# A change to a kernel

A Trainium2 kernel in raw Bass for eight cores. Each change is traced through the code before it is run; then its result is given, and at the end why.

## The inputs

From the reference program:

~~~python
D_MODEL = 1024
BATCH = 1
SEQ = 1024
DEPTH = 1
N_MEM = 256
MLSTM_HEADS = 4
MLSTM_HEAD_DIM = D_MODEL // 8
SB_HEADS = 4
SB_HEAD_DIM = D_MODEL // 16
MEM_HEADS = 4
MEM_HEAD_DIM = D_MODEL // 16
D_MLSTM = MLSTM_HEADS * MLSTM_HEAD_DIM
D_SB = SB_HEADS * SB_HEAD_DIM
D_MEMX = MEM_HEADS * MEM_HEAD_DIM
D_MIX = D_MLSTM + D_SB + D_MEMX
CONV_WIDTH = 4
CHUNK = 128
Q_BLOCK = 128
EPS = 1e-6
SPLIT_SIZES = (D_MLSTM,) * 5 + (MLSTM_HEADS, MLSTM_HEADS) + (D_SB,) * 4 + (D_MEMX,) * 2
D_IN = sum(SPLIT_SIZES)
kernel_name = "hybrid_mlstm_stickbreak_memxattn_layer"
_drawn_inputs = setup_inputs
def setup_inputs(seed: int = 0) -> dict:
    key = jax.random.key(seed)
    ks = jax.random.split(key, 16)
    f32 = jnp.float32
    nrm = lambda k, s: jax.random.normal(k, s, f32)
    return {
        "x": nrm(ks[0], (BATCH, SEQ, D_MODEL)),
        "mem": nrm(ks[1], (BATCH, N_MEM, D_MODEL)),
        "g_pre": 1.0 + 0.05 * nrm(ks[2], (D_MODEL,)),
        "w_in": nrm(ks[3], (D_MODEL, D_IN)) * D_MODEL ** -0.5,
        "conv_w": nrm(ks[4], (CONV_WIDTH, 2 * D_MLSTM)) * CONV_WIDTH ** -0.5,
        "conv_b": 0.01 * nrm(ks[5], (2 * D_MLSTM,)),
        "i_bias": 0.1 * nrm(ks[6], (MLSTM_HEADS,)),
        "f_bias": jnp.linspace(3.0, 6.0, MLSTM_HEADS, dtype=f32) + 0.1 * nrm(ks[7], (MLSTM_HEADS,)),
        "g_mlstm_head": 1.0 + 0.05 * nrm(ks[8], (D_MLSTM,)),
        "g_sb_head": 1.0 + 0.05 * nrm(ks[9], (D_SB,)),
        "g_mem_head": 1.0 + 0.05 * nrm(ks[10], (D_MEMX,)),
        "g_mem": 1.0 + 0.05 * nrm(ks[11], (D_MODEL,)),
        "w_mem_kv": nrm(ks[12], (D_MODEL, 2 * D_MEMX)) * D_MODEL ** -0.5,
        "w_out": nrm(ks[13], (D_MIX, D_MODEL)) * D_MIX ** -0.5,
        "g_post": 1.0 + 0.05 * nrm(ks[14], (D_MODEL,)),
    }
def setup_inputs(seed=0):
    import zlib
    import numpy as np
    out = dict(_drawn_inputs(seed))
    spreads = {}
    factors = {'conv_b': 21.575,
     'i_bias': 200.0,
     'g_mlstm_head': 15.199,
     'g_sb_head': 4.649,
     'g_mem_head': 4.639,
     'g_mem': 3.259}
    for name, (base, spread) in spreads.items():
        noise = np.random.default_rng([zlib.crc32(name.encode()), seed]).standard_normal(out[name].shape)
        drawn = base * np.exp(spread * noise) if base else spread * noise
        out[name] = __import__('jax').numpy.asarray(drawn.astype(out[name].dtype))
    for name, factor in factors.items():
        out[name] = (out[name] * factor).astype(out[name].dtype)
    return out
~~~

## The kernel

This version passes the check below. Parts that the changes do not touch are left out, as marked.

~~~python
from contextlib import ExitStack
import concourse.bass as bass
from concourse import mybir
ALU = mybir.AluOpType
ACT = mybir.ActivationFunctionType
AX_X = mybir.AxisListType.X
F32 = mybir.dt.float32
F32R = mybir.dt.float32r
BF16 = mybir.dt.bfloat16
NCORES = 8
P = 128
S = 1024
D = 1024
KT = D // P
NT = S // P
OWN = NT - 1
PRIOR = S - P
HALF = 512
# ... lines 19 to 21 left out
DA = 64
# ... lines 23 to 28 left out
C_QM, C_KM, C_VM, C_OM, C_ZM, C_IF = 0, 512, 1024, 1536, 2048, 2560
C_QS, C_KS, C_VS, C_ZS, C_QC, C_ZC = 2568, 2824, 3080, 3336, 3592, 3848
PT_CW, PT_CB, PT_GPRE, PT_GMEM, PT_GHEAD, N_PT = 0, 32, 40, 48, 56, 64
PW = 256
GW = 2 * H
VSW = PW + GW
HOME = {"k_s": "S0", "mem_k": "S1", "mem_v": "S2", "v_s": "T", "k_m0": "S1", "q_s": "S2", "q_c": "S0", "q_m0": "S2",
        "v_m0": "S0", "k_m1": "S1", "q_m1": "S2", "z_c": "K", "z_s": "T", "v_m1": "S0", "o_m0": "S2", "z_m0": "K",
        "o_m1": "T", "z_m1": "S1", "out2": "S2", "out3": "K", "out0": "H0", "out1": "H1"}
PANELS = list(HOME)
PANEL_COL = {"k_s": C_KS, "q_s": C_QS, "q_c": C_QC, "k_m0": C_KM, "k_m1": C_KM + PW, "q_m0": C_QM, "q_m1": C_QM + PW,
             "z_s": C_ZS, "z_c": C_ZC, "v_m0": C_VM, "v_m1": C_VM + PW, "o_m0": C_OM, "o_m1": C_OM + PW,
             "z_m0": C_ZM, "z_m1": C_ZM + PW}
IN_PANELS = list(PANEL_COL)
# ... lines 43 to 53 stand in the diff
BANK |= {"q_m2": 0, "q_m3": 1, "k_m20": 2, "k_m21": 3, "z_sc": 0, "k_m30": 2, "k_m31": 3}
BANK |= {f"v_m1_{OWN}": 1, "oz0": 0}
BANK |= {f"v_m1_{t}": (1, 2, 3)[t % 3] for t in range(OWN)}
BANK |= {"oz1": 0, "out_b": 3, "out_a": 2}
GROUPS = list(BANK)
G = {name: n for n, name in enumerate(GROUPS)}
X_PARTS = [(0, slice(0, HALF)), (0, slice(HALF, S))] + [(k, slice(0, S)) for k in range(1, KT)]
WARM_UP = 24
LOW = 2 * KT
WEIGHTS_STAY = [(0, i, k) for k in range(KT) for i in range(2)] + [(1, 0, k) for k in range(KT)]
WEIGHTS_MOVE = [(i, 0, k) for k in range(KT) for i in range(2)] + [(0, 1, k) for k in range(KT)]
# ... lines 65 to 67 left out
def hybrid_block(nc, x, x_t, gate_in, mem, mem_t, params, w_in, w_vs, w_mem, w_out, g_post, out):
    with ExitStack() as ctx:
        def sem(name):
            return ctx.enter_context(nc.semaphore(name))
        at = {"next": -(-nc.sbuf_base // 64) * 64}
        size = {F32: 4, F32R: 4, BF16: 2}
        def region(nbytes):
# ... lines 75 to 77 left out
            return {"at": base, "end": at["next"], "base": base}
        def place(reg, name, shape, dt=F32):
# ... lines 80 to 84 left out
            assert reg["at"] <= reg["end"], name
            return t
        def again(reg, skip=0):
            return {"at": reg["base"] + skip, "end": reg["end"]}
# ... lines 89 to 91 left out
        r_kst, r_t, r_k = region(2 * PANEL), region(2 * KT * VSW * 4), region(H * S * 4)
        r_v = [region(NT * 2 * VW * 4) for _ in range(2)]
        r_bc = region(S * 4)
        r_c = {"at": at["next"], "end": nc.sbuf_top}
# ... lines 96 to 105 left out
        panel_at("VS", r_t, "wvs", VSW)
        panel_at("T", r_t, "wt")
        panel_at("K", r_kst, "wk")
        def home_of(name):
            return "VS" if name == "v_s" else HOME[name]
        def w_part(name, i):
            home = home_of(name)
            if home[0] == "H":
                n = int(home[1])
                return ht[:, i, :, PW * n:PW * n + PW]
            return (w_hi_of, w_lo_of)[i][home][:, :, :]
        def w_raw(name):
            home = home_of(name)
            if home[0] == "H":
                n = int(home[1])
                return x_raw[:, :, PW * n:PW * n + PW]
            return w_raw_of[home][:, :, :]
# ... lines 123 to 129 left out
        xr_45 = place(again(r_k), "xr_45", [P, 2, D])
        k_s = place(again(r_k, 2 * S * 4), "k_s", [P, 2, S])
# ... lines 132 to 135 left out
        v_m = [place(again(r_v[p]), f"v_m_{p}", [P, NT, 2, VW]) for p in range(2)]
        xr_67 = place(again(r_v[0]), "xr_67", [P, 2, D])
        mraw = place(again(r_v[1]), "mraw", [P, 2, D])
        v_s = place(again(r_v[1]), "v_s", [P, NT, H * DA])
# ... lines 140 to 148 left out
        r_q["end"] = r_c["at"]
# ... lines 150 to 153 left out
        r_kv["end"] = r_c["at"]
# ... lines 155 to 160 left out
        r_n["end"] = r_c["at"]
# ... lines 162 to 169 left out
        r_os["end"] = r_c["at"]
# ... lines 171 to 173 left out
        r_gate["end"] = r_c["at"]
        q = again(r_gate)
        q_c = place(q, "q_c", [P, 2, P])
        tri = place(q, "tri", [P, 2, P])
        mrow = place(q, "mrow", [H, 2, P])
        gt = place(q, "gt", [P, NT, 2 * H])
        lf, fabs = (place(q, name, [P, NT, H]) for name in ("lf", "fabs"))
        gate_par = place(q, "gate_par", [P, NT + 2 * H])
        ok, gbias = gate_par[:, 0:NT], gate_par[:, NT:NT + 2 * H]
        okneg = place(q, "okneg", [P, NT])
# ... lines 184 to 187 left out
        r_sq["end"] = r_c["at"]
# ... lines 189 to 194 left out
        la = place(r_c, "la", [P, NT, H])
        mm = place(r_c, "mm", [P, 2, H])
        cols = place(r_c, "cols", [P, NT + 2, H])
        lf_behind = cols[:, 0:OWN, :]
        onec = place(r_c, "onec", [P, 1])
        ssx = place(r_c, "ssx", [P, NT + 2])
        rsx = place(r_c, "rsx", [P, NT + 2])
# ... lines 202 to 208 left out
        ss8, ss4 = means[:, 0:2 * H], means[:, 2 * H:3 * H]
        sso = place(r_c, "sso", [P, 2])
        rso = place(r_c, "rso", [P, 1])
        ps = ctx.enter_context(nc.psum_tensor("ps", [P, 8 * HALF], F32))
        def bank(b, n=HALF, off=0, parts=P):
# ... lines 214 to 226 stand in the diff
        kc_copied, ks_copied, kc_scaled, ks_scaled, ks_high, ks_lowed = (sem(n) for n in (
            "kc_copied", "ks_copied", "kc_scaled", "ks_scaled", "ks_high", "ks_lowed"))
        ks_moved = [sem(f"ks_moved{h}") for h in range(H)]
# ... lines 230 to 236 stand in the diff
            "ct_done", "cols_log", "cols_ready", "dm_masked", "d_ready"))
        mem_scores_done, mx_ready, p_ready = sem("mem_scores_done"), sem("mx_ready"), sem("p_ready")
        p_turned, pct_ready, mem_sums_done = (sem(n) for n in ("p_turned", "pct_ready", "mem_sums_done"))
        z_done, k_ready, b_ready, a_ready, t_done, t_copied, av_done, os_ready = (sem(n) for n in (
            "z_done", "k_ready", "b_ready", "a_ready", "t_done", "t_copied", "av_done", "os_ready"))
        cv_scaled, cv_first, cv_sum, cv_sig, cv_out = (sem(n) for n in (
            "cv_scaled", "cv_first", "cv_sum", "cv_sig", "cv_out"))
        zsc_sig, y_sc = sem("zsc_sig"), sem("y_sc")
        ones_set = sem("ones_set")
        v_ready = [sem(f"v_ready{p}") for p in range(2)]
        kt_done, kw_ready, kv_done = sem("kt_done"), sem("kw_ready"), sem("kv_done")
        st_done, sd_ready, n_done, ns_first, cst_ready, inter_done, ns_done = (sem(n) for n in (
            "st_done", "sd_ready", "n_done", "ns_first", "cst_ready", "inter_done", "ns_done"))
        oz_sig, z_gated, g_done, y_m = (sem(n) for n in ("oz_sig", "z_gated", "g_done", "y_m"))
        yt_done, yt_high, yt_low = sem("yt_done"), sem("yt_high"), sem("yt_low")
        out_squared, res_ready = sem("out_squared"), sem("res_ready")
        self_act, self_dve, self_pool = sem("self_act"), sem("self_dve"), sem("self_pool")
# ... lines 254 to 260 left out
        def release_of(name):
            return bank_free[BANK[name]], sum(BANK[n] == BANK[name] for n in GROUPS[:G[name] + 1])
# ... lines 263 to 266 left out
        def conv_no(kind, a):
            return CONV.index((kind, a)) + 1
# ... lines 269 to 277 left out
        def _(sp):
            x3 = x.rearrange("(t p) d -> p t d", p=P)
            mem3 = mem.rearrange("(t p) d -> p t d", p=P)
            fetched = []
            def panel(name, after=()):
                assert name == PANELS[len(fetched)], name
                before = [n for n in fetched if HOME[n] == HOME[name]]
# ... lines 285 to 300 stand in the diff
            sp.wait_ge(pj_done, G["k_s11"] + 1)
            sp.dma_start(xr_03[:, :, :], x3[:, 0:4, :]).then_inc(s_x[2], 16)
            sp.dma_start(gate_par[:, :], gate_in).then_inc(s_gate, 16)
            panel("k_m0")
            panel("q_s")
            sp.wait_ge(sq_act, 5)
            sp.wait_ge(sq_dve, 5)
            panel("q_c")
            for h in range(H):
                sp.wait_ge(ks_lowed, h + 1)
                sp.dma_start(head_part(k_stack, h + 1)[:, h, :].bitcast(F32),
                             head_part(ks_low, h)[:, h // 2, :].bitcast(F32)).then_inc(ks_moved[h], 16)
            panel("q_m0")
            panel("v_m0")
            panel("k_m1")
            panel("q_m1")
            sp.wait_ge(z_done, H)
            panel("z_c")
            sp.wait_ge(av_done, H)
            panel("z_s")
            panel("v_m1")
# ... lines 322 to 325 left out
            sp.wait_ge(kv_done, len(ROUNDS))
            sp.wait_ge(n_done, 1)
            sp.dma_start(x_own[:, :], x[PRIOR:S, :]).then_inc(s_end, 16)
            sp.dma_start(gpost[:, :], bass.AP(g_post.tensor, 0, [[0, P], [1, D]])).then_inc(s_end, 16)
            panel("out2")
            panel("out3")
            sp.wait_ge(pj_done, G["v_m1_1"] + 1)
            panel("out0")
            sp.wait_ge(pj_done, G["v_m1_3"] + 1)
            panel("out1")
            for half in range(2):
                sp.wait_ge(res_ready, half + 1)
                cs = slice(HALF * half, HALF * half + HALF)
                sp.dma_start(out[:, cs], result[:, cs]).then_inc(s_result, 16)
            sp.wait_ge(s_result, 32)
        @block.gpsimd
        def _(pool):
# ... lines 343 to 363 left out
            for name in LOW_POOL:
                pool.wait_ge(w_hi, SPLIT.index(name) + 1)
                raw, hi, lo = w_raw(name), w_part(name, 0), w_part(name, 1)
                for k in range(0, KT, 2):
                    ks = slice(k, k + 2)
                    ins = pool.tensor_tensor(lo[:, ks, :], raw[:, ks, :], hi[:, ks, :].bitcast(F32), ALU.subtract)
                ins.then_inc(w_lo_pool, 1)
        @block.tensor
        def _(pe):
            htp, mtp = (ht[:, 0], ht[:, 1]), (mt[:, 0], mt[:, 1])
            def wait_high(name):
                pe.wait_ge(w_hi, SPLIT.index(name) + 1)
            def wait_low(name):
                if name in LOW_POOL:
                    pe.wait_ge(w_lo_pool, LOW_POOL.index(name) + 1)
                else:
                    pe.wait_ge(w_lo, SPLIT.index(name) + 1)
            def open_group(name):
                before = [n for n in GROUPS[:G[name]] if BANK[n] == BANK[name]]
                if before:
                    pe.wait_ge(*release_of(before[-1]))
                return BANK[name]
# ... lines 386 to 394 stand in the diff
            def features(name, panel, a, tok, first=0, end=3 * KT, src=htp):
                if first == 0:
                    open_group(name)
                last = product(bank(BANK[name], tok.stop - tok.start),
                               lambda i, k: w_part(panel, i)[:, k, P * a:P * a + P],
                               lambda j, k: src[j][:, k, tok], WEIGHTS_STAY, panel, first, end)
                if end == 3 * KT:
                    last.then_inc(pj_done, 1)
                return last
            def tokens(name, panels, t, src=htp):
                open_group(name)
                for a, panel in enumerate(panels):
                    n = VSW if panel == "v_s" else PW
                    last = product(bank(BANK[name], n, PW * a), lambda i, k: src[i][:, k, P * t:P * t + P],
                                   lambda j, k: w_part(panel, j)[:, k, 0:n], WEIGHTS_MOVE, panel)
                last.then_inc(pj_done, 1)
            def token_part(name, panel, t, part):
                if part == 0:
                    open_group(name)
                last = product(bank(BANK[name], PW), lambda i, k: htp[i][:, k, P * t:P * t + P],
                               lambda j, k: w_part(panel, j)[:, k, :], WEIGHTS_MOVE, panel, KT * part, KT * part + KT)
                if part == 2:
                    last.then_inc(pj_done, 1)
            pe.wait_ge(ident_ready, 1)
            for _ in range(WARM_UP):
                last = pe.matmul(bank(7, P), ident[:, :], ident[:, :], start=True, stop=True)
# ... lines 421 to 454 stand in the diff
                    last.then_inc(bc_done, 1)
            def gate_sums():
                pe.wait_ge(lf_ready, 1)
                pe.wait_ge(consts_ready, 1)
                pe.matmul(bank(7, OWN * H, H), tri[:, 0, :], lf[:, 0:OWN, :], start=True, stop=False,
# ... lines 460 to 462 left out
                pe.matmul(bank(7, H, NT * H), tri[:, 1, :], lf[:, OWN, :], start=False, stop=True,
                          skip_group_check=True).then_inc(sums_done, 1)
            def key_part(a, half, part):
                features(f"k_m{a}{half}", f"k_m{a // 2}", a % 2, slice(HALF * half, HALF * half + HALF), KT * part,
# ... lines 467 to 487 left out
            def sb_scores(h):
# ... lines 489 to 496 left out
                for n in range(2):
                    keys = slice(HALF * n, HALF * n + HALF)
# ... lines 499 to 501 left out
                pe.matmul(bank(5, P, HALF - P), identb[:, :], maskb[:, :], start=False, stop=True).then_inc(z_done, 1)
# ... lines 503 to 512 left out
            def sb_values(h):
# ... lines 514 to 516 left out
                for t in range(NT):
                    last = pe.matmul(bank(7, DA, DA * h), share_of(h)[:, P * t:P * t + P],
                                     v_s[:, t, DA * h:DA * h + DA], start=(t == 0), stop=(t == NT - 1))
                last.then_inc(av_done, 1)
            def own_queries(m):
                b, panel, a = open_group(f"q_m{m}"), f"q_m{m // 2}", m % 2
                tok = slice(PRIOR - HALO, S)
                wait_high(panel)
                for k in range(KT):
                    pe.matmul(bank(b, 2 * NQ).rearrange("p (i t) -> p i t", i=2),
                              w_part(panel, 0)[:, k, P * a:P * a + P], ht[:, :, k, tok], start=(k == 0), stop=False)
                wait_low(panel)
                for k in range(KT):
                    last = pe.matmul(bank(b, NQ, NQ), w_part(panel, 1)[:, k, P * a:P * a + P], ht[:, 0, k, tok],
                                     start=False, stop=(k == KT - 1))
                last.then_inc(pj_done, 1)
# ... lines 533 to 703 left out
            for half in range(2):
                for part in range(3):
                    key_part(3, half, part)
# ... lines 707 to 725 left out
            open_group("oz1")
            tokens_of = lambda a, panel, first, end: product(
                bank(BANK["oz1"], PW, PW * a), lambda i, k: htp[i][:, k, PRIOR:S],
                lambda j, k: w_part(panel, j)[:, k, :], WEIGHTS_MOVE, panel, first, end)
# ... lines 730 to 732 left out
            tokens_of(0, "o_m1", KT, LOW)
            inter(1)
            tokens_of(0, "o_m1", LOW, 3 * KT)
            tokens_of(1, "z_m1", 0, 3 * KT).then_inc(pj_done, 1)
            def y_part(k, i):
                return yt_sc[i][:, k - H, :] if k >= H else yt_m[k // 2][i][:, k % 2, :]
            def output_b(ks, first, last_of_all):
                for k in ks:
                    for n, (i, j) in enumerate(PASSES):
                        for a, panel in enumerate(("out2", "out3")):
                            ins = pe.matmul(bank(BANK["out_b"], PW, PW * a), y_part(k, i), w_part(panel, j)[:, k, :],
                                            start=(first and k == ks[0] and n == 0 and a == 0),
                                            stop=(last_of_all and k == ks[-1] and n == 2 and a == 1),
                                            skip_group_check=True)
                return ins
            def output_a(ks, first, last_of_all):
                for k in ks:
                    for n, (i, j) in enumerate(PASSES):
                        ins = pe.matmul(bank(BANK["out_a"]), y_part(k, i), htp[j][:, k, 0:HALF],
                                        start=(first and k == ks[0] and n == 0),
                                        stop=(last_of_all and k == ks[-1] and n == 2))
# ... lines 754 to 757 left out
            open_group("out_a")
            wait_low("out1")
            output_a(early, True, False)
            open_group("out_b")
# ... lines 762 to 767 left out
            output_b([2, 3], False, True).then_inc(pj_done, 1)
            output_a([2, 3], False, True).then_inc(pj_done, 1)
        @block.scalar
        def _(act):
            chain = Chain(act, self_act)
            def func(dst, src, f, **kwargs):
                return act.activation(dst, src, f, **kwargs)
            act.dma_start(pt[:, :], params).then_inc(s_par, 16)
            for n in range(KT // 2):
                ks = slice(2 * n, 2 * n + 2)
                act.dma_start(w_raw("k_s")[:, ks, :], w_in[IN_PANELS.index("k_s")][:, ks, :]).then_inc(s_ks[n], 16)
            act.preload_act_table_set("natural_log_exp_and_others")
            raised = []
            def high(name):
                assert name == SPLIT[len(raised)], name
                raised.append(name)
                act.wait_ge(s_raw[HOME[name]], 16 * sum(HOME[n] == HOME[name] and n != "k_s"
                                                        for n in PANELS[:PANELS.index(name) + 1]))
                func(w_part(name, 0), w_raw(name), ACT.Copy).then_inc(w_hi, 1)
            def x_high(n):
                k, tok = X_PARTS[n]
                act.wait_ge(s_xt[n], 16)
                func(ht[:, 0, k, tok], x_raw[:, k, tok], ACT.Copy, scale=pt[:, PT_GPRE + k:PT_GPRE + k + 1]
                     ).then_inc(hi_done, 1)
            def copy_group(name, dst, n, copied, count):
                act.wait_ge(pj_done, G[name] + 1)
                func(dst, bank(BANK[name], n), ACT.Copy).then_inc(copied, 1)
# ... lines 795 to 827 stand in the diff
            squares(xr_67[:, 0, :], 6)
            act.wait_ge(s_mem, 16)
            squares(mraw[:, 0, :], NT)
            for n in range(2):
                copy_group(f"mem_v{n}", v_c[:, n, :], NM, kc_copied, n + 3)
            act.wait_ge(s_x[2], 16)
            squares(xr_03[:, 0, :], 0)
            squares(xr_03[:, 2, :], 2)
# ... lines 836 to 838 left out
            high("k_m0")
            high("q_s")
            high("q_c")
            act.wait_ge(bc_done, 1)
            func(rs_bc[:, :], ps[:, 4 * HALF:6 * HALF], ACT.Copy).then_inc(bc_ready, 1)
            func(rm_bc[:, :], bank(6, NM), ACT.Copy).then_inc(bc_ready, 1)
            for h in range(H):
                act.wait_ge(ks_scaled, h // 2 + 1)
                func(head_part(k_stack, h)[:, h, :], head_part(k_s, h)[:, h // 2, :], ACT.Copy).then_inc(ks_high, 1)
# ... lines 848 to 852 left out
            act.wait_ge(pj_done, G["q_sc"] + 1)
            b = BANK["q_sc"]
            for i in range(2):
                func(q_twice[:, :, i, :], bank(b, PW).rearrange("p (h e) -> p h e", h=H), ACT.Copy, scale=own_rs)
            func(sq[:, 0:PW], bank(b, PW, PW), ACT.Copy, scale=own_rs).then_inc(qt_ready, 1)
            act.wait_ge(qt_ready, 1)
            act.sem_inc(bank_free[b], 1)
# ... lines 860 to 866 stand in the diff
                c = func(pc[:, NM * h:NM * h + NM], bank(4 + h % 2, NM, NM * (h // 2)), ACT.Exp,
                         bias=nmx[:, at_max:at_max + 1], scale=DA ** -0.5, accum_out=sums[:, h:h + 1])
            c.then_inc(p_ready, 1)
            act.wait_ge(cols_log, 1)
            func(cols[:, 0:NT + 1, :], cols[:, 0:NT + 1, :], ACT.Exp).then_inc(cols_ready, 1)
            act.wait_ge(dm_masked, 1)
            for h in range(H):
                c = func(dm[:, h, :], dm[:, h, :], ACT.Exp, bias=cols[:, NT + 1, h:h + 1])
            c.then_inc(d_ready, 1)
            act.preload_act_table_set("sigmoid_and_others")
            def conv_first(kind, a):
                src, first, dst, c = conv_tile(kind, a)
                act.wait_ge(cv_scaled, conv_no(kind, a))
                func(dst, src[:, first:], ACT.Identity, bias=pt[:, PT_CB + c:PT_CB + c + 1],
                     scale=pt[:, PT_CW + 3 * KT + c:PT_CW + 3 * KT + c + 1]).then_inc(cv_first, 1)
            def conv_sigmoid(kind, a):
                src, first, dst, c = conv_tile(kind, a)
                act.wait_ge(cv_sum, conv_no(kind, a))
                func(src[:, first:], dst, ACT.Sigmoid).then_inc(cv_sig, 1)
            z = ps[:, 4 * HALF:6 * HALF]
# ... lines 887 to 895 left out
            def copy_values(p, n, t):
                name = f"v_m{p}_{t}"
                act.wait_ge(pj_done, G[name] + 1)
                func(v_m[p][:, t, :, 0:DH], bank(BANK[name], PW).rearrange("p (h e) -> p h e", h=2), ACT.Copy,
                     scale=rsx[:, t:t + 1]).then_inc(v_ready[p], 1)
                act.wait_ge(v_ready[p], n + 1)
                act.sem_inc(bank_free[BANK[name]], 1)
            def turned_shares(part):
                act.wait_ge(p_turned, part + 1)
                func(pc_t[:, HALF * part:HALF * part + HALF], bank(6), ACT.Copy).then_inc(pct_ready, 1)
# ... lines 906 to 910 left out
            def turned_high(n, dst, width, first):
                act.wait_ge(yt_done, n)
                for m in range(width // P):
                    c = func(dst[0][:, m, :], bank(6, P, P * m), ACT.Copy,
                             scale=pt[:, PT_GHEAD + first + m:PT_GHEAD + first + m + 1])
                c.then_inc(yt_high, 1)
# ... lines 917 to 922 stand in the diff
            sb_beta(1)
            sb_keep(2)
            conv_first("k", 0)
            sb_beta(2)
            conv_first("q", 0)
# ... lines 928 to 937 left out
            high("k_m1")
            for n, t in enumerate(V_ORDER[2:4]):
                copy_values(0, n + 2, t)
            conv_sigmoid("k", 1)
            high("q_m1")
            for n, t in enumerate(V_ORDER[4:6]):
                copy_values(0, n + 4, t)
            high("z_c")
            high("z_s")
            for n, t in enumerate(V_ORDER[6:]):
                copy_values(0, n + 6, t)
            high("v_m1")
# ... lines 950 to 953 left out
            high("o_m0")
            conv_first("k", 2)
            act.wait_ge(pj_done, G["z_sc"] + 1)
            func(gates[:, HALF:D], bank(BANK["z_sc"]), ACT.Sigmoid, scale=own_rs).then_inc(zsc_sig, 1)
            conv_sigmoid("k", 2)
            high("z_m0")
            norm_factors(1, slice(0, 2 * H + 2))
            act.preload_act_table_set("sigmoid_and_others")
            conv_first("k", 3)
            high("o_m1")
            copy_values(1, 0, V_ORDER[0])
            turned_high(1, yt_sc, HALF, H)
            def gate_sigmoid(p):
                act.wait_ge(pj_done, G[f"oz{p}"] + 1)
                if p:
                    act.wait_ge(z_gated, 1)
                func(og[:, :], bank(BANK[f"oz{p}"]), ACT.Sigmoid, scale=own_rs).then_inc(oz_sig, 1)
            conv_sigmoid("k", 3)
            gate_sigmoid(0)
            high("z_m1")
            copy_values(1, 1, V_ORDER[1])
            high("out2")
            copy_values(1, 2, V_ORDER[2])
            copy_values(1, 3, V_ORDER[3])
            high("out3")
            copy_values(1, 4, V_ORDER[4])
            high("out0")
            copy_values(1, 5, V_ORDER[5])
            turned_high(2, yt_m[0], PW, 0)
            high("out1")
# ... lines 984 to 986 left out
            norm_factors(2, slice(2 * H + 2, 3 * H))
            turned_high(3, yt_m[1], PW, 2)
            act.wait_ge(pj_done, G["out_b"] + 1)
            func(bank(4), bank(BANK["out_b"]), ACT.Square, accum_out=sso[:, 0:1]).then_inc(out_squared, 1)
            act.wait_ge(pj_done, G["out_a"] + 1)
            func(bank(5), bank(BANK["out_a"]), ACT.Square, accum_out=sso[:, 1:2]).then_inc(out_squared, 1)
            act.wait_ge(out_squared, 2)
            act.wait_ge(means_ready, 4)
            chain(func(rso[:, :], sso[:, 1:2], ACT.Ln, scale=1.0 / D, bias=sso[:, 0:1]))
            func(rso[:, :], rso[:, :], ACT.Exp, scale=-0.5).then_inc(norms_ready, 1)
        @block.vector
# ... lines 998 to 1005 stand in the diff
                dve.wait_ge(hi_done, n + 1)
                dve.scalar_tensor_tensor(out=ht[:, 1, k, tok], in0=x_raw[:, k, tok],
                                         scalar=pt[:, PT_GPRE + k:PT_GPRE + k + 1],
                                         in1=ht[:, 0, k, tok].bitcast(F32), op0=ALU.mult, op1=ALU.subtract
                                         ).then_inc(lo_done, 1)
            lowered = []
            def low(name):
                assert name == SPLIT[len(lowered)], name
                lowered.append(name)
                dve.wait_ge(w_hi, SPLIT.index(name) + 1)
                dve.tensor_tensor(w_part(name, 1), w_raw(name), w_part(name, 0).bitcast(F32), ALU.subtract
                                  ).then_inc(w_lo, 1)
            dve.wait_ge(s_par, 16)
            for n, (k, tok) in enumerate(X_PARTS):
                x_low(n)
                if k and k % 2 == 0 or k == KT - 1:
                    m = k // 2 - 1 if k < KT - 1 else k // 2
                    dve.wait_ge(ks_hi, m + 1)
# ... lines 1024 to 1029 stand in the diff
                dve.scalar_tensor_tensor(out=mt[:, 1, k, :], in0=m_raw[:, k, :],
                                         scalar=pt[:, PT_GMEM + k:PT_GMEM + k + 1], in1=mt[:, 0, k, :].bitcast(F32),
                                         op0=ALU.mult, op1=ALU.subtract).then_inc(m_lo, 1)
# ... lines 1033 to 1040 stand in the diff
            squares(xr_67[:, 1, :], 7)
            dve.wait_ge(s_mem, 16)
            squares(mraw[:, 1, :], NT + 1)
            dve.wait_ge(s_x[2], 16)
            squares(xr_03[:, 1, :], 1)
            squares(xr_03[:, 3, :], 3)
            dve.wait_ge(sq_act, 5)
            dve.tensor_scalar(rsx[:, :], ssx[:, :], 1.0 / D, EPS, ALU.mult, ALU.add).then_inc(means_ready, 1)
            dve.wait_ge(factors_ready, 1)
            def low_part_of_keys(h):
                dve.wait_ge(ks_high, h + 1)
                dve.tensor_tensor(head_part(ks_low, h)[:, h // 2, :], head_part(k_s, h)[:, h // 2, :],
                                  head_part(k_stack, h)[:, h, :].bitcast(F32), ALU.subtract).then_inc(ks_lowed, 1)
            def values_scaled(t):
                dve.wait_ge(pj_done, G[f"v_s{t}"] + 1)
                b = BANK[f"v_s{t}"]
                dve.tensor_scalar(gt[:, t, :], bank(b, GW, PW), rsx[:, t:t + 1], None, ALU.mult)
                chain(dve.tensor_scalar(v_s[:, t, :], bank(b, PW), rsx[:, t:t + 1], None, ALU.mult))
                dve.sem_inc(bank_free[b], 1)
            for t in range(4):
                values_scaled(t)
# ... lines 1062 to 1073 stand in the diff
            def per_head(t):
                return t.unsqueeze(2).broadcast_to([P, NT, H])
            dve.wait_ge(s_gate, 16)
            chain(dve.tensor_tensor(gt[:, :, :], gt[:, :, :], gbias.unsqueeze(1).broadcast_to([P, NT, 2 * H]), ALU.add))
            i_pre, f_pre = gt[:, :, 0:H], gt[:, :, H:2 * H]
            dve.scalar_tensor_tensor(out=fabs[:, :, :], in0=f_pre, scalar=-1.0, in1=f_pre, op0=ALU.mult, op1=ALU.max
# ... lines 1080 to 1085 left out
            chain(dve.scalar_tensor_tensor(out=lf[:, :, :], in0=f_pre, scalar=0.0, in1=fabs[:, :, :], op0=ALU.min,
                                           op1=ALU.subtract))
# ... lines 1088 to 1098 left out
            dve.tensor_tensor(v_c[:, :, :], v_c[:, :, :], rsx[:, NT:NT + 2].unsqueeze(2).broadcast_to([P, 2, H * DA]),
# ... lines 1100 to 1105 left out
            dve.tensor_copy(bcol[:, :], bank(7, H, NT * H))
            dve.tensor_tensor(la[:, OWN, :], la[:, OWN, :], bank(7, H, NT * H), ALU.subtract).then_inc(gm_ready, 1)
            dve.wait_ge(q_ready, 1)
            dve.tensor_tensor(qs_lo[:, :, :].rearrange("p m t -> p (m t)"), bank(5),
                              q_hi[:, :, :].rearrange("p m t -> p (m t)").bitcast(F32), ALU.subtract).then_inc(q_low, 1)
# ... lines 1111 to 1117 left out
            chain(dve.tensor_reduce(mx[:, :], ps[:, 4 * HALF:6 * HALF].rearrange("p (h m) -> p h m", h=H), AX_X,
# ... lines 1119 to 1122 left out
            dve.tensor_tensor(cols[:, 0:OWN, :], prior, mm[:, 0, :].unsqueeze(1).broadcast_to([P, OWN, H]),
                              ALU.subtract)
            dve.tensor_tensor(cols[:, OWN, :], mm[:, 0, :], mm[:, 1, :], ALU.subtract)
            dve.scalar_tensor_tensor(out=cols[:, NT, :], in0=bcol[:, :], scalar=-1.0, in1=mm[:, 1, :], op0=ALU.mult,
                                     op1=ALU.subtract)
            dve.tensor_copy(cols[:, NT + 1, :], la[:, OWN, :]).then_inc(cols_log, 1)
            dve.tensor_tensor(dm[:, :, :], bank(7).rearrange("p (h t) -> p h t", h=H),
                              maskd[:, :].unsqueeze(1).broadcast_to([P, H, P]), ALU.add).then_inc(dm_masked, 1)
            def conv_scale(kind, a):
                src = conv_tile(kind, a)[0]
                if kind == "q":
                    b = BANK[f"q_m{a}"]
                    dve.wait_ge(pj_done, G[f"q_m{a}"] + 1)
                    chain(dve.tensor_copy(q_lo[:, :], bank(b, NQ, NQ)))
                    chain(dve.tensor_tensor(src, bank(b, NQ), q_lo[:, :], ALU.add))
                    dve.sem_inc(bank_free[b], 1)
                    dve.tensor_tensor(src, src, rs_bc[:, PRIOR - HALO:S], ALU.mult).then_inc(cv_scaled, 1)
                else:
                    b = BANK[f"k_m{a}0"]
                    dve.wait_ge(pj_done, G[f"k_m{a}1"] + 1)
                    dve.tensor_tensor(src, ps[:, b * HALF:b * HALF + S], rs_bc[:, :], ALU.mult).then_inc(cv_scaled, 1)
                    dve.wait_ge(cv_scaled, conv_no(kind, a))
                    dve.sem_inc(bank_free[b], 1)
                    dve.sem_inc(bank_free[b + 1], 1)
            def conv_taps(kind, a):
                src, first, dst, c = conv_tile(kind, a)
                width = S if kind == "k" else NQ
                dve.wait_ge(cv_first, conv_no(kind, a))
                for j in (2, 1, 0):
# ... lines 1152 to 1154 left out
                    ins = dve.scalar_tensor_tensor(out=o, in0=src[:, max(first - back, 0):width - back], scalar=w,
# ... lines 1156 to 1159 left out
            def conv_gate(kind, a):
                src, first, dst, c = conv_tile(kind, a)
                dve.wait_ge(cv_sig, conv_no(kind, a))
                dve.scalar_tensor_tensor(out=dst, in0=dst, scalar=DH ** -0.5 if kind == "k" else 1.0,
                                         in1=src[:, first:], op0=ALU.mult, op1=ALU.mult).then_inc(cv_out, 1)
# ... lines 1165 to 1169 left out
            def sb_share(h):
                dve.wait_ge(b_ready, h + 1)
                dve.tensor_tensor(beta[:, 0:S - 1], beta[:, 0:S - 1], keep_of(h)[:, 1:S], ALU.mult
                                  ).then_inc(a_ready, 1)
            def sb_turned(h, part):
                dve.wait_ge(t_done, 2 * h + part + 1)
# ... lines 1176 to 1187 stand in the diff
            sb_share(1)
# ... lines 1189 to 1196 stand in the diff
            sb_turned(2, 0)
            sb_scan(3)
            sb_turned(2, 1)
            conv_scale("k", 1)
            sb_share(3)
# ... lines 1202 to 1204 left out
            sb_turned(3, 0)
            low("k_m1")
            sb_turned(3, 1)
# ... lines 1208 to 1249 left out
            def pair_sums(p):
                hs = slice(2 * p, 2 * p + 2)
# ... lines 1252 to 1261 left out
                chain(dve.tensor_tensor(den[:, hs], den[:, hs], cols[:, NT, hs], ALU.max))
# ... lines 1263 to 1269 left out
            def pair_factors(p):
                hs = slice(2 * p, 2 * p + 2)
                dve.wait_ge(norms_ready, p + 1)
                chain(dve.tensor_tensor(cf4[:, hs], ss4[:, hs], r4[:, hs], ALU.mult))
            def gate_pair(p):
# ... lines 1275 to 1280 left out
                dve.sem_inc(bank_free[b], 1)
# ... lines 1282 to 1322 left out
            dve.sem_inc(bank_free[BANK["z_sc"]], 1)
# ... lines 1324 to 1366 left out
def kernel(**inputs):
# ... lines 1368 to 1379 left out
    w_in = inputs["w_in"]
    g_head = np.concatenate([inputs[n] for n in ("g_mlstm_head", "g_sb_head", "g_mem_head")])
    w_vs = np.concatenate([panels(w_in, [C_VS], PW)[0], panels(w_in, [C_IF], GW)[0]], axis=2)
# ... lines 1383 to 1405 left out
    args = [nc.dram_tensor(n, maps[0][n].shape, f32, kind="ExternalInput").ap() for n in names]
    args.append(nc.dram_tensor("out", (P, D), f32, kind="ExternalOutput").ap())
# ... lines 1408 to 1410 left out
~~~

## The check

Each version is built for the chip and then run in the instruction-level simulator with its race detector on. The run must end, and the outputs must be finite and agree with the reference within bounds. A version can fail by a data race, a semaphore race, a deadlock, NaN or inf, wrong values, a read of memory that it has not written, or a refusal by the build. The simulator fills memory that was never written with NaN and refuses most reads of bytes that still belong to an earlier tile.

## Change 1, to the kernel above

~~~diff
--- before.py
+++ after.py
@@ -43,11 +43,11 @@
 LAST_USE = {"k_s": "k_s11", "mem_k": "mem_k1", "mem_v": "mem_v1", "v_s": "v_s7", "k_m0": "k_m11", "q_s": "q_sc", "q_c": "q_sc",
             "q_m0": "q_m1", "v_m0": "v_m0_6", "k_m1": "k_m31", "q_m1": "q_m3", "z_s": "z_sc", "z_c": "z_sc",
             "o_m0": "oz0", "z_m0": "oz0"}
-SPLIT = ["mem_k", "mem_v", "v_s", "k_m0", "q_s", "q_c", "q_m0", "v_m0", "k_m1", "q_m1", "z_c", "z_s", "v_m1",
+SPLIT = ["mem_k", "mem_v", "k_m0", "q_s", "q_c", "q_m0", "v_m0", "k_m1", "q_m1", "z_c", "z_s", "v_m1",
          "o_m0", "z_m0", "o_m1", "z_m1", "out2", "out3", "out0", "out1"]
 LOW_POOL = ["out2", "out3", "out0", "out1"]
-BANK = {"k_s00": 0, "k_s01": 1, "k_s10": 2, "k_s11": 3, "mem_k0": 0, "mem_k1": 1, "mem_v0": 2, "mem_v1": 3}
-BANK |= {f"v_s{t}": t % 4 for t in range(NT)}
+BANK = {"k_s00": 0, "k_s01": 1, "k_s10": 2, "k_s11": 3} | {f"v_s{t}": 4 + t for t in range(NT // 2)}
+BANK |= {"mem_k0": 0, "mem_k1": 1, "mem_v0": 2, "mem_v1": 3} | {f"v_s{t}": t % 4 for t in range(NT // 2, NT)}
 BANK |= {"q_sc": 0, "k_m00": 2, "k_m01": 3, "k_m10": 0, "q_m0": 2, "q_m1": 3, "k_m11": 1}
 V_ORDER = [OWN] + list(range(OWN))
 BANK |= {f"v_m0_{t}": (n + 2) % 4 for n, t in enumerate(V_ORDER)}
@@ -214,13 +214,13 @@
             return ps[0:parts, b * HALF + off:b * HALF + off + n]
         s_par, s_gate, s_end, s_result, s_mt, s_mem = (sem(n) for n in (
             "s_par", "s_gate", "s_end", "s_result", "s_mt", "s_mem"))
-        s_ks = [sem(f"s_ks{i}") for i in range(KT // 2)]
+        s_ks, s_vs = ([sem(f"s_{n}s{i}") for i in range(KT // 2)] for n in "kv")
         s_xt = [sem(f"s_xt{i}") for i in range(KT + 1)]
         s_x = [sem(f"s_x{i}") for i in range(3)]
         s_raw = {home: sem(f"s_raw_{home}") for home in ("S0", "S1", "S2", "T", "K", "H0", "H1", "H2")}
         ident_ready, consts_ready, warm_ready = sem("ident_ready"), sem("consts_ready"), sem("warm_ready")
-        ks_hi, ks_lo, hi_done, lo_done, m_hi, m_lo = (sem(n) for n in (
-            "ks_hi", "ks_lo", "hi_done", "lo_done", "m_hi", "m_lo"))
+        ks_hi, ks_lo, vs_hi, vs_lo, hi_done, lo_done, m_hi, m_lo = (sem(n) for n in (
+            "ks_hi", "ks_lo", "vs_hi", "vs_lo", "hi_done", "lo_done", "m_hi", "m_lo"))
         sq_act, sq_dve, means_ready, factors_ready, bc_done, bc_ready = (sem(n) for n in (
             "sq_act", "sq_dve", "means_ready", "factors_ready", "bc_done", "bc_ready"))
         norms_ready = sem("norms_ready")
@@ -230,7 +230,7 @@
         qt_ready, qt_done, q_ready, q_low = sem("qt_ready"), sem("qt_done"), sem("q_ready"), sem("q_low")
         w_hi, w_lo, w_lo_pool = sem("w_hi"), sem("w_lo"), sem("w_lo_pool")
         pj_done = sem("pj_done")
-        bank_free = [sem(f"bank_free{b}") for b in range(4)]
+        bank_free = [sem(f"bank_free{b}") for b in range(8)]
         fabs_ready, fsoft, lf_ready, sums_done, gm_ready, gmt_done, mrow_ready = (sem(n) for n in (
             "fabs_ready", "fsoft", "lf_ready", "sums_done", "gm_ready", "gmt_done", "mrow_ready"))
         ct_done, cols_log, cols_ready, dm_masked, d_ready = (sem(n) for n in (
@@ -285,16 +285,18 @@
                 fetched.append(name)
                 if before and before[-1] in LAST_USE:
                     sp.wait_ge(pj_done, G[LAST_USE[before[-1]]] + 1)
-                src = (w_mem[("mem_k", "mem_v").index(name)] if name in ("mem_k", "mem_v") else w_vs if name == "v_s"
-                       else w_out[int(name[3])] if name[:3] == "out" else w_in[IN_PANELS.index(name)])
+                src = (w_mem[("mem_k", "mem_v").index(name)] if name in ("mem_k", "mem_v") else w_out[int(name[3])] if name[:3] == "out" else w_in[IN_PANELS.index(name)])
                 sp.dma_start(w_raw(name), src).then_inc(s_raw[HOME[name]], 16)
             fetched.append("k_s")
             for n, (k, tok) in enumerate(X_PARTS):
                 sp.dma_start(x_raw[:, k, tok], x_t[:, k, tok]).then_inc(s_xt[n], 16)
+                if n % 2 == 0 and n < KT:
+                    ks = slice(n, n + 2)
+                    sp.dma_start(w_raw("v_s")[:, ks, :], w_vs[:, ks, :]).then_inc(s_vs[n // 2], 16)
             panel("mem_k")
             sp.dma_start(m_raw[:, :, :], mem_t).then_inc(s_mt, 16)
             panel("mem_v")
-            panel("v_s")
+            fetched.append("v_s")
             sp.dma_start(xr_45[:, :, :], x3[:, 4:6, :]).then_inc(s_x[0], 16)
             sp.dma_start(xr_67[:, :, :], x3[:, 6:8, :]).then_inc(s_x[1], 16)
             sp.dma_start(mraw[:, :, :], mem3).then_inc(s_mem, 16)
@@ -386,9 +388,9 @@
             def product(dst, stat, move, passes, panel, first=0, end=3 * KT):
                 for n in range(first, end):
                     i, j, k = passes[n]
-                    if n == 0 and panel != "k_s":
+                    if n == 0 and panel not in ("k_s", "v_s"):
                         wait_high(panel)
-                    if n == LOW and panel != "k_s":
+                    if n == LOW and panel not in ("k_s", "v_s"):
                         wait_low(panel)
                     last = pe.matmul(dst, stat(i, k), move(j, k), start=(n == 0), stop=(n == 3 * KT - 1))
                 return last
@@ -421,34 +423,47 @@
             last.then_inc(warm_ready, 1)
             def keys_of(half, a, first, end):
                 features(f"k_s{half}{a}", "k_s", a, slice(HALF * half, HALF * half + HALF), first, end)
-            def keys_low(n):
-                pe.wait_ge(ks_lo, n + 1)
+            def early_values(first, end):
+                for t in range(NT // 2):
+                    if first == 0:
+                        open_group(f"v_s{t}")
+                    last = product(bank(BANK[f"v_s{t}"], VSW), lambda i, k: htp[i][:, k, P * t:P * t + P],
+                                   lambda j, k: w_part("v_s", j)[:, k, :], WEIGHTS_MOVE, "v_s", first, end)
+                    if end == 3 * KT:
+                        last.then_inc(pj_done, 1)
+            def low_passes(n, end):
+                pe.wait_ge(ks_lo, end // 2)
                 for half in range(2):
                     for a in range(2):
-                        keys_of(half, a, LOW + 2 * n, LOW + 2 * n + 2)
+                        keys_of(half, a, LOW + n, LOW + end)
+                pe.wait_ge(vs_lo, end // 2)
+                early_values(LOW + n, LOW + end)
             for k in range(KT):
                 if k % 2 == 0:
                     pe.wait_ge(ks_hi, k // 2 + 1)
-                for i, ready in enumerate((hi_done, lo_done)):
-                    for half in range(2):
+                for half in range(2):
+                    for i, ready in enumerate((hi_done, lo_done)):
                         pe.wait_ge(ready, k + 2 if k else half + 1)
                         for a in range(2):
                             keys_of(half, a, 2 * k + i, 2 * k + i + 1)
+                    if half == 0:
+                        if k % 2 == 0:
+                            pe.wait_ge(vs_hi, k // 2 + 1)
+                        early_values(2 * k, 2 * k + 2)
                 if k in (4, 6):
-                    keys_low(k // 2 - 2)
-            pe.wait_ge(ks_lo, KT // 2)
-            for half in range(2):
-                for a in range(2):
-                    keys_of(half, a, LOW + 4, 3 * KT)
+                    low_passes(k - 4, k - 2)
+            low_passes(4, KT)
             pe.wait_ge(m_lo, KT)
             for n in range(2):
                 features(f"mem_k{n}", "mem_k", n, slice(0, NM), src=mtp)
             for t in range(2):
                 tokens(f"mem_v{t}", ("mem_v",), t, mtp)
-            for t in range(NT):
+            for t in range(NT // 2, NT):
                 tokens(f"v_s{t}", ("v_s",), t)
                 if t == 5:
                     pe.wait_ge(factors_ready, 1)
+                    for b in range(4, 8):
+                        pe.wait_ge(bank_free[b], 1)
                     for m in range(NT + 2):
                         last = pe.transpose(bank(4 + m // 4, P, P * (m % 4)), rsx[:, m:m + 1].broadcast_to([P, P]),
                                             ident[:, :])
@@ -795,33 +810,39 @@
                 act.wait_ge(copied, count)
                 act.sem_inc(bank_free[BANK[name]], 1)
             def squares(src, t):
-                chain(func(ps[:, 4 * HALF:6 * HALF], src, ACT.Square, accum_out=ssx[:, t:t + 1]))
+                chain(func(src, src, ACT.Square, accum_out=ssx[:, t:t + 1]))
                 act.sem_inc(sq_act, 1)
             def keys_high(n):
                 act.wait_ge(s_ks[n], 16)
                 ks = slice(2 * n, 2 * n + 2)
                 func(w_part("k_s", 0)[:, ks, :], w_raw("k_s")[:, ks, :], ACT.Copy).then_inc(ks_hi, 1)
+            def values_high(n):
+                act.wait_ge(s_vs[n], 16)
+                ks = slice(2 * n, 2 * n + 2)
+                func(w_part("v_s", 0)[:, ks, :], w_raw("v_s")[:, ks, :], ACT.Copy).then_inc(vs_hi, 1)
             keys_high(0)
             act.wait_ge(s_par, 16)
-            for n in range(3):
-                x_high(n)
+            x_high(0)
+            values_high(0)
+            x_high(1)
+            x_high(2)
             for n in range(1, KT // 2):
                 keys_high(n)
                 x_high(2 * n + 1)
+                values_high(n)
                 x_high(2 * n + 2)
             high("mem_k")
             act.wait_ge(s_mt, 16)
             for k in range(KT):
                 func(mt[:, 0, k, :], m_raw[:, k, :], ACT.Copy, scale=pt[:, PT_GMEM + k:PT_GMEM + k + 1]
                      ).then_inc(m_hi, 1)
+            high("mem_v")
+            act.wait_ge(s_x[0], 16)
+            squares(xr_45[:, 0, :], 4)
             for half in range(2):
                 for a in range(2):
                     copy_group(f"k_s{half}{a}", k_s[:, a, HALF * half:HALF * half + HALF], HALF, ks_copied,
                                2 * half + a + 1)
-            high("mem_v")
-            high("v_s")
-            act.wait_ge(s_x[0], 16)
-            squares(xr_45[:, 0, :], 4)
             for n in range(2):
                 copy_group(f"mem_k{n}", k_c[:, n, :], NM, kc_copied, n + 1)
             act.wait_ge(s_x[1], 16)
@@ -860,7 +881,6 @@
             act.wait_ge(qt_done, 1)
             func(q_hi[:, :, :].rearrange("p m t -> p (m t)"), bank(5), ACT.Copy).then_inc(q_ready, 1)
             func(q_c[:, :, :].rearrange("p m t -> p (m t)"), bank(4, PW), ACT.Copy).then_inc(q_ready, 1)
-            high("q_m0")
             act.wait_ge(mx_ready, 1)
             for h in range(H):
                 at_max = 2 * (h % 2) + h // 2
@@ -917,6 +937,7 @@
             sb_keep(0)
             sb_beta(0)
             turned_shares(0)
+            high("q_m0")
             sb_keep(1)
             turned_shares(1)
             high("v_m0")
@@ -998,8 +1019,8 @@
         def _(dve):
             chain = Chain(dve, self_dve)
             def squares(src, t):
-                chain(dve.scalar_tensor_tensor(out=ps[:, 6 * HALF:8 * HALF], in0=src, scalar=1.0, in1=src, op0=ALU.mult,
-                                               op1=ALU.mult, accum_out=ssx[:, t:t + 1]))
+                chain(dve.scalar_tensor_tensor(out=src, in0=src, scalar=1.0, in1=src, op0=ALU.mult, op1=ALU.mult,
+                                               accum_out=ssx[:, t:t + 1]))
                 dve.sem_inc(sq_dve, 1)
             def x_low(n):
                 k, tok = X_PARTS[n]
@@ -1024,6 +1045,9 @@
                     ks = slice(2 * m, 2 * m + 2)
                     dve.tensor_tensor(w_part("k_s", 1)[:, ks, :], w_raw("k_s")[:, ks, :],
                                       w_part("k_s", 0)[:, ks, :].bitcast(F32), ALU.subtract).then_inc(ks_lo, 1)
+                    dve.wait_ge(vs_hi, m + 1)
+                    dve.tensor_tensor(w_part("v_s", 1)[:, ks, :], w_raw("v_s")[:, ks, :],
+                                      w_part("v_s", 0)[:, ks, :].bitcast(F32), ALU.subtract).then_inc(vs_lo, 1)
             low("mem_k")
             for k in range(KT):
                 dve.wait_ge(m_hi, k + 1)
@@ -1033,8 +1057,6 @@
             low("mem_v")
             dve.wait_ge(ident_ready, 1)
             dve.tensor_copy(sel[:, :, :], ident[0:H, 0:H].unsqueeze(2).broadcast_to([H, H, P]))
-            dve.wait_ge(warm_ready, 1)
-            low("v_s")
             dve.wait_ge(s_x[0], 16)
             squares(xr_45[:, 1, :], 5)
             dve.wait_ge(s_x[1], 16)
@@ -1062,12 +1084,12 @@
             low("k_m0")
             values_scaled(4)
             low("q_s")
-            values_scaled(5)
-            low("q_c")
             dve.wait_ge(bc_ready, 1)
             dve.wait_ge(ks_copied, 4)
             for m in range(2):
                 dve.tensor_tensor(k_s[:, m, :], k_s[:, m, :], rs_bc[:, :], ALU.mult).then_inc(ks_scaled, 1)
+            values_scaled(5)
+            low("q_c")
             values_scaled(6)
             low_part_of_keys(0)
             values_scaled(7)
@@ -1176,12 +1198,12 @@
                 if part == 0:
                     dve.wait_ge(a_ready, h + 1)
                 dve.tensor_copy(share_of(h)[:, HALF * part:HALF * part + HALF], bank(6)).then_inc(t_copied, 1)
-            low("q_m0")
             sb_scan(0)
             sb_share(0)
             for h in range(H):
                 dve.wait_ge(ks_moved[h], 16)
             conv_scale("k", 0)
+            low("q_m0")
             sb_scan(1)
             sb_turned(0, 0)
             sb_turned(0, 1)
@@ -1189,8 +1211,8 @@
             low("v_m0")
             sb_turned(1, 0)
             sb_scan(2)
+            sb_turned(1, 1)
             conv_scale("q", 0)
-            sb_turned(1, 1)
             sb_share(2)
             conv_scale("q", 1)
             conv_taps("k", 0)
~~~

### Trace

1. The hunks, in order.
   - `SPLIT` loses `v_s`. `BANK` gives `v_s0..3` banks 4..7 and `v_s4..7` banks 0..3, placed around the `mem_*` groups.
   - New semaphores: `s_vs` (four), `vs_hi`, `vs_lo`; `bank_free` grows from 4 to 8.
   - SP: `panel()` drops its `w_vs` case. Four `w_vs` slices are fetched among the x parts on `s_vs`, and `panel("v_s")` becomes `fetched.append("v_s")`.
   - PE: `product` skips the panel waits for `v_s`. `early_values` and `low_passes` are new, the token loop is cut to t = 4..7, and waits on `bank_free[4..7]` stand before the transposes.
   - ACT: `squares` works in place, `values_high` is new, `high("mem_v")` and the squares move before the key copies, `high("v_s")` goes, and `high("q_m0")` moves later.
   - DVE: `squares` works in place, a `v_s` low part is added, and `warm_ready` with `low("v_s")` goes. `values_scaled(5)`, `low("q_m0")` and `sb_turned(1, 1)` move.

2. Group numbering. `G` gives k_s00, k_s01, k_s10, k_s11 = 0..3, v_s0..3 = 4..7, mem_k0/1 = 8, 9, mem_v0/1 = 10, 11, v_s4..7 = 12..15, q_sc = 16. The last call `low_passes(4, KT)` has end = 8, so LOW + 8 = 24 = 3 * KT. The four key groups bump `pj_done` to 4 in the order 00, 01, 10, 11, then `early_values` takes it to 8. This matches `G`.

3. Are the early products complete?
   - k = 0: `early_values(0, 2)` takes passes (0,0,0) and (1,0,0) on tokens 0..511, after `hi_done` 1 and `lo_done` 1 of half 0 and `vs_hi` 1.
   - k = 4: passes 8 and 9, after `vs_hi` 3 from the even-k wait, then `low_passes(0, 2)` waits `ks_lo` 1 and `vs_lo` 1 for passes 16, 17.
   - k = 7: passes 14 and 15, then 20..23 after `ks_lo` 4 and `vs_lo` 4.
   - k = 6 gave 18, 19.
   
   All 24 passes occur once, with `start` only at 0 and `stop` only at 23.

4. Can the early producers stall? ACT runs keys_high(0), x_high(0), values_high(0), x_high(1), x_high(2), then for n = 1..3 keys_high, x_high, values_high, x_high. DVE at k = 2, 4, 6, 7 waits `ks_hi` and `vs_hi` of 1, 2, 3, 4, and none of these waits on PE. SP issues `s_vs[n // 2]` at n = 0, 2, 4, 6. The early phase ends.

5. Banks 4..7. Warm-up writes bank 7 on PE before `v_s3` does, and the Trainium skill's TensorE page says matmuls start and complete in program order. Both `squares` no longer write PSUM, so the removed `warm_ready` wait guards nothing printed there. `values_scaled(0..3)` waits `pj_done` 5..8, chains its read, then bumps `bank_free[4..7]`; PE waits 1 on each before `pe.transpose(bank(4 + m // 4...`. That overwrite is ordered.

6. Does the new `release_of` count hold? Bank 0 is k_s00 (1), mem_k0 (2), v_s4 (3), q_sc (4), and each is freed once by its reader. The same holds for banks 1..3 up to v_s7.

7. In-place squares: each slice `xr_*` or `mraw` is squared by one engine. ACT has 45:0, 67:0, mraw:0, 03:0 and 03:2; DVE has the others. The residual uses `x_own`, a separate fetch. No printed later reader of the raw rows appears. The accumulated value goes to `ssx` and not to the squared tile.

8. DVE now waits `bc_ready` before `values_scaled(5)`. PE issues the broadcasts at t == 5, before v_s6. v_s5 uses bank 1, which needs only mem_k1 freed, so the broadcast does not need `values_scaled(5)`. ACT reaches its copies after `high("q_c")`. That fetch needs `sq_act` and `sq_dve` 5, and both are given before. No cycle here.

9. SP's panel bookkeeping. `PANELS` begins k_s, mem_k, mem_v, v_s, k_m0. `fetched` has four names when `panel("k_m0")` runs, so the assert passes. The removed `panel("v_s")`, however, also carried `.then_inc(s_raw[HOME[name]], 16)` with `HOME["v_s"] = "T"`. Its replacement increments `s_vs[...]` only. Does a waiter on `s_raw["T"]` still count it?

10. The waiter is ACT's `high`: `act.wait_ge(s_raw[HOME[name]], 16 * sum(HOME[n] == HOME[name] and n != "k_s" for n in PANELS[:PANELS.index(name) + 1]))`. The diff does not touch it, and it excludes only `k_s`. The panels with home T are v_s, z_s and o_m1, in that order.
    - `high("z_s")`: the prefix up to z_s holds v_s and z_s, sum 2, so it waits for 32.
    - Increments before that: none for v_s, 16 for z_s. The semaphore stands at 16.
    
    The other homes: S0 keeps k_s excluded; S1, S2 and K have no v_s in them. Only T is short.

11. Can a later fetch supply the other 16? Home T's next is o_m1. In `panel("o_m1")`, `before` is [v_s, z_s] and `before[-1]` is z_s. `LAST_USE["z_s"]` is "z_sc", so SP first waits `pj_done >= G["z_sc"] + 1`. The group z_sc is the product that uses z_s, and `product` calls `wait_high("z_s")`, which is `w_hi >= SPLIT.index("z_s") + 1`. That increment comes from the copy behind ACT's blocked wait. The call lines of o_m1 and z_sc are left out, but `panel` and `LAST_USE` fix the order whatever their place. ACT waits for SP, SP for PE, PE for ACT: a closed cycle.

12. Moves of `q_m0`. `SPLIT` keeps q_m0 between q_c and v_m0, and both ACT and DVE keep that order, so the asserts pass. PE's exact call sites are left out. Of the projection groups, `conv_scale("k", 0)` reads only k_m00/01. The conv and turned swaps touch no `s_raw` count. Where the `VS` raw bytes lie is also left out, so an overlap with earlier loads cannot be judged.

13. Weighing. The early v_s path, its banks and the reuse of banks 4..7 are ordered. The load semaphore of home T is 16 short for `high("z_s")` on every schedule, and the only remaining source stands behind it. ACT is expected to stop there for ever, with PE, DVE and SP following. The forecast is a deadlock.

Verdict before the run: it deadlocks (chance of passing: 4 in 100).

### Result

The version deadlocked.

~~~text
DeadlockException: Deadlock detected!
simulate(): machine quiescent with 20 timeline(s) still parked — deadlock:
  core 0 I-1354: parked on SemWait { wait: SyncWait { sync_type: semaphore, id: 170, ant_name: Some("bank_free0"), wait_mode: sem_ge_imm, wait_value: Some(7), wait_reg: None }, receive_overhead_ns: 12 }
  core 0 I-208: parked on SemWait { wait: SyncWait { sync_type: semaphore, id: 169, ant_name: Some("pj_done"), wait_mode: sem_ge_imm, wait_value: Some(33), wait_reg: None }, receive_overhead_ns: 0 }
  core 0 I-2333: parked on SemWait { wait: SyncWait { sync_type: semaphore, id: 129, ant_name: Some("s_raw_T"), wait_mode: sem_ge_imm, wait_value: Some(32), wait_reg: None }, receive_overhead_ns: 8 }
  core 0 I-259: parked on SemWait { wait: SyncWait { sync_type: semaphore, id: 166, ant_name: Some("w_hi"), wait_mode: sem_ge_imm, wait_value: Some(17), wait_reg: None }, receive_overhead_ns: 35 }
[cut]
~~~

## Trying a fix

Step 10 found it: `s_raw_T` parked at 32 is ACT's `high("z_s")`, which still counts `v_s`. PE's `bank_free0` 7 is `q_m2` awaiting ACT's later `v_m0_5` copy, and `w_hi` 17 is Pool awaiting `out2`. `high` must skip `v_s`, as `k_s`.

~~~diff
--- before.py
+++ after.py
@@ -797,5 +797,5 @@
                 assert name == SPLIT[len(raised)], name
                 raised.append(name)
-                act.wait_ge(s_raw[HOME[name]], 16 * sum(HOME[n] == HOME[name] and n != "k_s"
+                act.wait_ge(s_raw[HOME[name]], 16 * sum(HOME[n] == HOME[name] and n not in ("k_s", "v_s")
                                                         for n in PANELS[:PANELS.index(name) + 1]))
                 func(w_part(name, 0), w_raw(name), ACT.Copy).then_inc(w_hi, 1)
~~~

`high("z_s")` now waits for 16 and `high("o_m1")` for 32, exactly the two fetches on `s_raw["T"]`; the other homes keep their counts. The old run already passed the early products and the reuse of banks 4 to 7. What remains is a race in left-out storage, such as the `VS` raw bytes, or a late order that the deadlock hid. Both look less likely than a pass. Chance of passing: 80 in 100.

The patched version passed the check.

The pass confirms the count: 16 for `z_s`, 32 for `o_m1`. It cures the fault, adds no order and gives up no part of the change. "must skip" is too strong, since another 16 on `s_raw["T"]` that does not stand behind that wait would also meet it. The printed panel waits show no second place to mend. The patched version was not run on a chip, and the change's other hunks were not tested one by one.

## Why change 1 failed

A `wait_ge` whose threshold is 16 times a count of loads can be met only if that many increments reach the semaphore without depending on what stands behind the wait. A counted load that increments another semaphore leaves it 16 short, unless something else supplies them. The rule comes from the code and the message. Before the change, `panel("v_s")` added the 16 that `high` counts. The Trainium skill's page on debugging hangs lists unsatisfiable semaphore waits as a cause of hangs, so a chip would hang too (not run).

The trace in hindsight. The forecast was right, by the true cause. Steps 9 and 10 decided it, and both hold.

Step 1 is loose on ACT: of its `squares` calls only `squares(xr_45[:, 0, :], 4)` moves before the key copies. Step 11's cycle through `z_sc` follows from the code, but the run stopped at an earlier link. `pj_done` 33 is `G["q_m3"] + 1`, likely SP inside `panel("o_m0")`, which stands before `o_m1` in `PANELS`, while PE is held at opening `q_m2`.

Steps 7 and 12 left doubts about later readers of the squared rows and about the `VS` bytes, both resting on left-out lines. The patched version keeps those lines and passes, which settles them for the simulator only.

To carry over. When a load is moved from a shared semaphore to its own, recount every wait on the shared one whose threshold counts that load, written out or computed from a list, here `high` for each later panel with the same `HOME`.
